# A change to a kernel

A Trainium2 kernel in Tile for eight cores. Each change is traced through the code before it is run; then its result is given, and at the end why.

## The inputs

From the reference program:

~~~python
D_MODEL = 1024
BATCH = 1
SEQ = 128
DEPTH = 1
DEC_BATCH = 1
DEC_SEQ = 1024
PAST_LEN = 128
GRID_W = 64
N_HEADS_A = 8
HEAD_K = 128
HEAD_V = 128
D_A = N_HEADS_A * HEAD_V
N_GROUPS_B = 4
GROUP_B = 128
D_B = N_GROUPS_B * GROUP_B
CHUNK = 32
EPS = 1e-6
SPLITS = (D_A, 2 * D_A, 3 * D_A, 4 * D_A, 5 * D_A, 5 * D_A + D_B, 5 * D_A + 2 * D_B,
          5 * D_A + 2 * D_B + D_MODEL)
D_IN = 5 * D_A + 2 * D_B + 2 * D_MODEL
kernel_name = "hgrn2_fnet_gated_diffusion_step"
_drawn_inputs = setup_float32
def setup_float32(seed: int = 0) -> dict:
    key = jax.random.key(0)
    ks = jax.random.split(key, 16)
    D = D_MODEL
    f32 = jnp.float32
    return {
        "x_prompt": jax.random.normal(ks[0], (BATCH, SEQ, D), f32),
        "x_sample": jax.random.normal(ks[1], (DEC_BATCH, DEC_SEQ, D), f32),
        "state_hgrn": 0.3 * jax.random.normal(ks[2], (DEC_BATCH, DEPTH, 2, N_HEADS_A, HEAD_K, HEAD_V), f32),
        "c": jax.random.normal(ks[3], (DEC_BATCH, D), f32),
        "c_ctx": jax.random.normal(ks[4], (D,), f32),
        "norm_w": 1.0 + 0.01 * jax.random.normal(ks[5], (DEPTH, D), f32),
        "w_ada": 0.5 * D ** -0.5 * jax.random.normal(ks[6], (DEPTH, D, 3 * D), f32),
        "b_ada": 0.02 * jax.random.normal(ks[7], (DEPTH, 3 * D), f32),
        "w_in": D ** -0.5 * jax.random.normal(ks[8], (DEPTH, D, D_IN), f32),
        "lb_raw": 0.5 * jax.random.normal(ks[9], (DEPTH, 2, D_A), f32),
        "gnorm_w": 1.0 + 0.01 * jax.random.normal(ks[10], (DEPTH, D_A), f32),
        "w_pa": D_A ** -0.5 * jax.random.normal(ks[11], (DEPTH, D_A, D), f32),
        "w_pb": D_B ** -0.5 * jax.random.normal(ks[12], (DEPTH, D_B, D), f32),
        "w_o": D ** -0.5 * jax.random.normal(ks[13], (DEPTH, D, D), f32),
        "final_norm_w": 1.0 + 0.01 * jax.random.normal(ks[14], (D,), f32),
    }
def setup_float32(seed=0):
    import zlib
    import numpy as np
    out = dict(_drawn_inputs(seed))
    spreads = {}
    factors = {'state_hgrn': 200.0, 'norm_w': 16.872, 'gnorm_w': 200.0, 'final_norm_w': 179.858}
    for name, (base, spread) in spreads.items():
        noise = np.random.default_rng([zlib.crc32(name.encode()), seed]).standard_normal(out[name].shape)
        drawn = base * np.exp(spread * noise) if base else spread * noise
        out[name] = __import__('jax').numpy.asarray(drawn.astype(out[name].dtype))
    for name, factor in factors.items():
        out[name] = (out[name] * factor).astype(out[name].dtype)
    return out
def setup_inputs():
    return {k: jnp.asarray(v).astype(jnp.bfloat16) for k, v in setup_float32(0).items()}
~~~

## The kernel

This version passes the check below. Lines that stand in the diff are not repeated here, as marked.

~~~python
import numpy as np
# ... lines 2 to 7 stand in the diff
AF = mybir.ActivationFunctionType
ALU = mybir.AluOpType
ALL = ("core_a", "core_b", "hbm")
EPS = 1e-6
T = 1152
NCH = 9
# ... lines 14 to 19 stand in the diff
        "gnorm_w": (None, ALL),
    }
def _tables():
    bf = ml_dtypes.bfloat16
    nf = 256
    freqs = 1.0 / (10000.0 ** (np.arange(nf, dtype=np.float64) / nf))
    def emb(n):
        a = np.arange(n, dtype=np.float64)[:, None] * freqs[None, :]
        return np.concatenate([np.sin(a), np.cos(a)], axis=-1).astype(bf)
    def dft(n, scale):
        j = np.arange(n)
        a = 2 * np.pi * ((j[:, None] * j[None, :]) % n) / n
        return (np.cos(a) * scale), (np.sin(a) * scale)
    cl, sl = dft(1024, 1 / 32.0)
    cp, sp = dft(128, 1 / np.sqrt(128.0))
    cc, sc = dft(128, 1 / np.sqrt(128.0))
    chan = np.concatenate(
        [cc.reshape(128, 2, 64), -sc.reshape(128, 2, 64)], axis=2
    ).transpose(1, 0, 2)
    s = np.arange(32)
    masks = np.zeros((6, 32, 32), np.uint8)
    masks[0] = np.eye(32)
    for i, m in enumerate((1, 2, 4, 8, 16)):
        same = (s[:, None] // (2 * m)) == (s[None, :] // (2 * m))
# ... lines 44 to 65 stand in the diff
    tab = {k: nc.inline_tensor(v, name="tab_" + k) for k, v in _tables().items()}
    y_prompt, y_sample, new_state = outs
    w_in = ins["w_in"]
    xs_d = ins["x_sample"]
    xp_d = ins["x_prompt"]
    from contextlib import ExitStack
    with ExitStack() as es:
        sb = es.enter_context(tc.sbuf_pool(name="sb", bufs=1))
# ... lines 74 to 154 stand in the diff
        nc.scalar.activation(csig[:], pc[:], AF.Sigmoid)
        csil = sb.tile([128, 8, 2], BF, name="csil")
        nc.vector.tensor_mul(
            csil[:].rearrange("p k v -> p v k"), csig[:].rearrange("p (v k) -> p v k", v=2), pc[:].rearrange("p (v k) -> p v k", v=2)
        )
        pm = bank([2, 384])
        for k in range(8):
            nc.tensor.matmul(pm[:], csil[:, k, :], wada[:, k, :], start=k == 0, stop=k == 7)
        mrow = sb.tile([2, 384], F32, name="mrow")
        nc.vector.tensor_add(mrow[:], pm[:], bada[:])
        mall = sb.tile([16, 384], F32, name="mall")
        with tc.collective(replica_groups=GROUPS, shared_outs=[mall[:]], sems=1) as cc:
            inc = cc.remote_dma_broadcast_einops(mall[:], mrow[:], remote_sem=cc.sems[0], repeat="R p c -> S (R p) c")
            cc.wait_inc(cc.sems[0], inc, acquire=[mall[:]])
        pmt = bank([128, 3, 16])
        for j in range(3):
            nc.tensor.transpose(pmt[:, j, :], mall[:, j * 128 : j * 128 + 128], identf[:])
        modt = sb.tile([128, 2, 24], F32, name="modt")
        for v in range(2):
            nc.vector.tensor_copy(
                modt[:, v, :].rearrange("p (r j) -> p j r", j=3), pmt[:].rearrange("p j (r v) -> p j r v", v=2)[:, :, :, v]
            )
        amul = sb.tile([128, 2, 8], F32, name="amul")
        for v in range(2):
# ... lines 179 to 224 stand in the diff
        qp_b = sb.tile([128, T], BF, name="qp_b")
        ksum = sb.tile([128, T], BF, name="ksum")
        za = sb.tile([128, T], BF, name="za")
# ... lines 228 to 296 stand in the diff
            kb_l, kb_r = lr(ks_b)
            if m <= 16:
                qc = wk.tile([128, T], BF, name="qc")
                kc = wk.tile([128, T], BF, name="kc")
                qc_l, qc_r = lr(qc)
                kc_l, kc_r = lr(kc)
                nc.vector.tensor_copy(qc_r, qf_r)
                nc.gpsimd.tensor_copy(qc_l, qb_l)
                nc.vector.tensor_copy(kc_l, kf_l)
                nc.scalar.copy(kc_r, kb_r)
                diag_level(li + 1, kc, qc)
            elif m == 32:
# ... lines 309 to 320 stand in the diff
            else:
# ... lines 322 to 337 stand in the diff
                        eng(
# ... lines 339 to 364 stand in the diff
                for n in range(nn):
                    nc.tensor.transpose(p[:, n, :], kk[:, (c0 + n) * 128 : (c0 + n) * 128 + 128], ident[:])
                nc.scalar.copy(kt[:, c0 : c0 + nn, :], p[:, 0:nn, :])
        stb = sb.tile([128, 2, 8, 128], BF, name="stb")
        stf = [s0[:, 0, :], s0[:, 1, :]]
# ... lines 370 to 376 stand in the diff
                n = st if d == 0 else 7 - st
# ... lines 378 to 433 stand in the diff
            p = bank([128, 512])
            for n in range(t0 // 128, (t0 + nn) // 128):
                o = p[:, n * 128 - t0 : n * 128 - t0 + 128]
                nc.tensor.matmul(o, vt[:, n, :], attf[:, n, :], start=True, stop=n == 8)
# ... lines 438 to 487 stand in the diff
            for d in range(nd):
                c0 = (d0 + d) * 128
                for k in range(8):
                    nc.tensor.matmul(po[:, d, :], wo[:, k, c0 : c0 + 128], mg[:, k, :], start=k == 0, stop=k == 7)
                q = d0 + d
                nc.vector.scalar_tensor_tensor(
                    z[:, q, 0:128], po[:, d, 0:128], modt[:, 0, 16 + q : 17 + q], xot[:, q, 0:128], op0=ALU.mult, op1=ALU.add
                )
                nc.vector.scalar_tensor_tensor(
                    z[:, q, 128:144], po[:, d, 128:144], modt[:, 1, 16 + q : 17 + q], xot[:, q, 128:144], op0=ALU.mult, op1=ALU.add
                )
        ys = cpool.tile([128, 1024], BF, name="ys")
        yp = cpool.tile([16, 1024], BF, name="yp")
        for (y, lo, n) in ((ys, 0, 128), (yp, 128, 16)):
            p = bank([128, 1024], BF)
            for k in range(8):
                nc.tensor.transpose(p[0:n, k * 128 : k * 128 + 128], z[:, k, lo : lo + n], ident[:])
            junk = wk.tile([128, 1024], BF, name="junk")
            s2 = wk.tile([128, 1], F32, name="s2")
            nc.scalar.activation(junk[0:n, :], p[0:n, :], AF.Square, accum_out=s2[0:n, :])
            s3 = wk.tile([128, 1], F32, name="s3")
            nc.vector.tensor_scalar(s3[0:n, :], s2[0:n, :], 1.0 / 1024, EPS, op0=ALU.mult, op1=ALU.add)
            nc.gpsimd.tensor_tensor(s3[0:n, :], s3[0:n, :], nhalf[0:n, 0:1], op=ALU.pow)
            nc.vector.scalar_tensor_tensor(y[:], p[0:n, :], s3[0:n, :], fnw[0:n, :], op0=ALU.mult, op1=ALU.mult)
        ysall = wpa
        ypall = wo[0:16]
        with tc.collective(replica_groups=GROUPS, shared_outs=[ysall[:], ypall], sems=2) as cc:
            i1 = cc.remote_dma_broadcast_einops(ysall[:], ys[:], remote_sem=cc.sems[0], repeat="R p f -> S p R f")
            i2 = cc.remote_dma_broadcast_einops(ypall, yp[:], remote_sem=cc.sems[1], repeat="R p f -> S p R f")
            cc.wait_inc(cc.sems[0], i1, acquire=[ysall[:]])
            cc.wait_inc(cc.sems[1], i2, acquire=[ypall])
        nc.sync.dma_start(out=y_sample[0].rearrange("(r p) f -> p r f", p=128), in_=ysall[:])
        nc.scalar.dma_start(out=y_prompt[0].rearrange("(r p) f -> p r f", p=16), in_=ypall)
~~~

## The check

Each version is built for the chip and then run in the instruction-level simulator with its race detector on. The run must end, and the outputs must be finite and agree with the reference within bounds. A version can fail by a data race, a semaphore race, a deadlock, NaN or inf, wrong values, a read of memory that it has not written, or a refusal by the build. The simulator fills memory that was never written with NaN and refuses most reads of bytes that still belong to an earlier tile. Tile gives a tile its slot at its first write; tiles of one tag take their slots in the order in which the code first writes them, while other ready work may be reordered; a deadlock over slots is found when the kernel is built. The race detector takes semaphore waits and drains, with what follows from them, as order. Queue order serves between TensorE's matmuls and transposes, except in the row-tile case below; on another engine it does not order a compute instruction's write after an earlier compute instruction's read, whatever the distance. It also counts as data races, when nothing orders them, two engines on one PSUM bank and 32-partition quadrant, reads included; two matmuls from different row tiles of one tiling mode into one bank and quadrant; and two Pool instructions in which different Q7 cores both read or both write the same 16 partitions, the cores being counted from each operand's start partition. A wait on an engine's compute instruction covers its earlier compute instructions. Most reads of SBUF or PSUM bytes last written under another tensor's name are refused, padding included.

## Change 1, to the kernel above

~~~diff
--- before.py
+++ after.py
@@ -2,6 +2,8 @@
 import ml_dtypes
 import concourse.bass as bass
 from concourse import mybir
+from concourse.libnrt import PhysicalAddress
+from concourse.replica_groups import get_dma_mask_from_physical, logical_to_physical_core_id
 BF = mybir.dt.bfloat16
 F32 = mybir.dt.float32
 U8 = mybir.dt.uint8
@@ -14,6 +16,7 @@
 GROUPS = [list(range(8))]
 def input_shard_spec():
     return {
+        "x_sample": (None, ALL, None),
         "w_ada": (None, None, ALL),
         "b_ada": (None, ALL),
         "state_hgrn": (None, None, None, ALL, None, None),
@@ -44,22 +47,47 @@
         diff = (s[:, None] // m) != (s[None, :] // m)
         masks[i + 1] = same & diff
     masks = np.tile(masks.transpose(1, 0, 2), (4, 1, 1))
-    sel = np.zeros((16, 16, 128), np.float32)
-    for r in range(16):
-        sel[r, r, :] = 1.0
+    chan = np.stack([np.concatenate([chan[e][64 * (1 - e) : 64 * (2 - e)], chan[e][64 * e : 64 * e + 64]]) for e in range(2)])
     fl = np.zeros((1024, 1040))
     fl[:, 0:513] = cl[:, 0:513]
     fl[:, 520:1032] = sl[:, 0:512]
     return {
         "posr": emb(16),
-        "posc": emb(64),
+        "posc": np.tile(emb(64), (2, 1)),
         "fl": fl.astype(bf),
         "cp": np.concatenate([cp, sp], axis=1).astype(bf),
         "chan": np.ascontiguousarray(chan).astype(bf),
         "masks": np.ascontiguousarray(masks),
+        "perm": np.eye(128)[:, [32 * (p % 4) + p // 4 for p in range(128)]].astype(bf),
         "ident": np.eye(128).astype(bf),
         "identf": np.eye(16).astype(np.float32),
     }
+def _arms(tc):
+    for arm in tc.SwitchCoreId([mybir.EngineType.Pool], n=128):
+        me = arm.logical % 8
+        phys = [logical_to_physical_core_id(arm.logical - me + r, arm.node_id_4, trn_type="TRN2") for r in range(8)]
+        yield me, [PhysicalAddress.from_phys(p) for p in phys], [get_dma_mask_from_physical(arm.pa.phys, p) for p in phys]
+def exchange(tc, cc, sem, pieces, n_eng=2):
+    for me, pa, legal in _arms(tc):
+        free = 0xFFFF
+        masks = {}
+        for r in sorted(range(8), key=lambda r: (bin(legal[r]).count("1"), (r - me) % 8)):
+            got = [1 << e for e in range(16) if legal[r] & free & (1 << e)][:n_eng]
+            assert len(got) == n_eng
+            masks[r] = sum(got)
+            free &= ~masks[r]
+        cc.remote_dma_fused(
+            [
+                bass.RemoteDMATransfer(
+                    dma_engine_mask=masks[r],
+                    pieces=[
+                        ([bass.Src(src)], [bass.Dst(dst, rid=pa[r].rid, pnc=pa[r].pnc, write_sem=sem.sem)])
+                        for src, dst in pieces(me, r)
+                    ],
+                )
+                for r in range(8)
+            ]
+        )
 def kernel(tc, ins, outs):
     nc = tc.nc
     pid = nc.partition_id()
@@ -74,81 +102,95 @@
         wk = es.enter_context(tc.sbuf_pool(name="wk", bufs=2))
         pa_cm = tc.sbuf_pool(name="pa", bufs=1)
         ap_ = pa_cm.__enter__()
-        ps = es.enter_context(tc.psum_pool(name="ps", bufs=8))
-        def bank(shape, dt=F32):
-            return ps.tile(shape, dt, tag="b", name="bank")
-        ident = sb.tile([128, 128], BF, name="ident")
-        nc.scalar.dma_start(out=ident[:], in_=tab["ident"][:, :])
-        identf = sb.tile([16, 16], F32, name="identf")
-        nc.scalar.dma_start(out=identf[:], in_=tab["identf"][:, :])
+        px_cm = tc.sbuf_pool(name="px", bufs=1)
+        px = px_cm.__enter__()
+        ps = es.enter_context(tc.psum_pool(name="ps", bufs=4))
+        def bank(shape, dt=F32, tag="s"):
+            return ps.tile(shape, dt, tag=tag, name="bank")
+        xt = sb.tile([128, 1024], BF, name="xt")
+        nc.sync.dma_start(out=xt[:], in_=xs_d[0])
         cvec = sb.tile([16, 128], BF, name="cvec")
         nc.scalar.dma_start(out=cvec[0:8, :], in_=ins["c"][0, :].rearrange("(k p) -> k p", p=128))
         nc.scalar.dma_start(out=cvec[8:16, :], in_=ins["c_ctx"][:].rearrange("(k p) -> k p", p=128))
-        wada = ap_.tile([128, 8, 384], BF, name="wada")
-        nc.scalar.dma_start(out=wada[:], in_=ins["w_ada"][0].rearrange("(k p) m -> p k m", p=128))
-        bada = sb.tile([2, 384], BF, name="bada")
-        for v in range(2):
-            nc.scalar.dma_start(out=bada[v : v + 1, :], in_=ins["b_ada"][:, :])
+        ident = sb.tile([128, 128], BF, name="ident")
+        nc.scalar.dma_start(out=ident[:], in_=tab["ident"][:, :])
         posc = sb.tile([128, 512], BF, name="posc")
-        posr = ap_.tile([128, 8, 512], BF, name="posr")
+        nc.sync.dma_start(out=posc[:], in_=tab["posc"][:, :])
+        wada = px.tile([128, 8, 384], BF, name="wada")
+        nc.sync.dma_start(out=wada[:], in_=ins["w_ada"][0].rearrange("(k p) m -> p k m", p=128))
+        rown = px.tile([128, 512], BF, name="rown")
         for h in range(2):
-            nc.sync.dma_start(out=posc[h * 64 : h * 64 + 64, :], in_=tab["posc"][:, :])
-            nc.sync.dma_start(
-                out=posr[h * 64 : h * 64 + 64, :, :],
-                in_=tab["posr"][:, :].rearrange("(i h) f -> h i f", h=2)[h : h + 1].broadcast_to([64, 8, 512]),
-            )
-        xt = ap_.tile([128, 9, 1024], BF, name="xt")
-        for i in range(8):
-            nc.sync.dma_start(out=xt[:, i, :], in_=xs_d[0, i * 128 : i * 128 + 128, :])
-        nc.sync.dma_start(out=xt[:, 8, :], in_=xp_d[0])
-        def wseg(col, n, name):
-            t = ap_.tile([128, 8, n], BF, name=name)
-            nc.sync.dma_start(out=t[:], in_=w_in[0, :, bass.ds(col, n)].rearrange("(k p) c -> p k c", p=128))
-            return t
-        w_q = wseg(pid * 128, 128, "w_q")
-        w_ff = wseg(pid * 128 + 1024, 128, "w_ff")
-        w_fb = wseg(pid * 128 + 2048, 128, "w_fb")
-        w_v = wseg(pid * 128 + 3072, 128, "w_v")
-        w_za = wseg(pid * 128 + 4096, 128, "w_za")
-        w_u = wseg((pid // 2) * 128 + 5120, 128, "w_u")
-        w_zb = wseg(pid * 64 + 5632, 64, "w_zb")
-        w_ga = wseg(pid * 128 + 6144, 128, "w_ga")
-        w_gb = wseg(pid * 128 + 7168, 128, "w_gb")
-        def col128(src, n, name, dt=BF):
-            t = sb.tile([128, n], dt, name=name)
-            nc.scalar.dma_start(out=t[:], in_=src.rearrange("(k p) -> p k", p=128))
-            return t
-        nw_b = col128(ins["norm_w"][0, :], 8, "nw_b")
-        gn_b = sb.tile([128, 1], BF, name="gn_b")
-        nc.scalar.dma_start(out=gn_b[:], in_=ins["gnorm_w"][0, :].unsqueeze(1))
-        s0 = sb.tile([128, 2, 128], BF, name="s0")
-        nc.scalar.dma_start(out=s0[:], in_=ins["state_hgrn"][0, 0, :, 0].rearrange("d c v -> c d v"))
-        masks = sb.tile([128, 6, 32], U8, name="masks")
-        nc.scalar.dma_start(out=masks[:], in_=tab["masks"][:, :, :])
-        chan = sb.tile([128, 128], BF, name="chan")
-        nc.scalar.dma_start(out=chan[:], in_=tab["chan"][bass.ds(pid % 2, 1), :, :].rearrange("a p c -> p (a c)"))
-        cp = sb.tile([128, 256], BF, name="cp")
-        nc.scalar.dma_start(out=cp[:], in_=tab["cp"][:, :])
-        xown = sb.tile([128, 1024], BF, name="xown")
-        nc.scalar.dma_start(out=xown[:], in_=xs_d[0, bass.ds(pid * 128, 128), :])
-        xpown = sb.tile([16, 1024], BF, name="xpown")
-        nc.scalar.dma_start(out=xpown[:], in_=xp_d[0, bass.ds(pid * 16, 16), :])
-        rown = sb.tile([128, 512], BF, name="rown")
-        for h in range(2):
-            nc.scalar.dma_start(
+            nc.gpsimd.dma_start(
                 out=rown[h * 64 : h * 64 + 64, :],
                 in_=tab["posr"][bass.ds(pid * 2 + h, 1), :].broadcast_to([64, 512]),
             )
-        fl = ap_.tile([128, 8, 1040], BF, name="fl")
-        nc.sync.dma_start(out=fl[:], in_=tab["fl"][:, :].rearrange("(k p) c -> p k c", p=128))
-        fnw = sb.tile([128, 1024], BF, name="fnw")
-        nc.scalar.dma_start(out=fnw[:], in_=ins["final_norm_w"][:].unsqueeze(0).broadcast_to([128, 1024]))
+        xp = px.tile([128, 1024], BF, name="xp")
+        nc.sync.dma_start(out=xp[:], in_=xp_d[0])
+        bada = sb.tile([2, 384], BF, name="bada")
+        nc.scalar.dma_start(out=bada[:], in_=ins["b_ada"][:, :].broadcast_to([2, 384]))
+        identf = sb.tile([16, 16], F32, name="identf")
+        nc.scalar.dma_start(out=identf[:], in_=tab["identf"][:, :])
+        nw_b = sb.tile([128, 8], BF, name="nw_b")
+        nc.scalar.dma_start(out=nw_b[:], in_=ins["norm_w"][0, :].rearrange("(k p) -> p k", p=128))
+        def wseg(segs, name):
+            t = ap_.tile([128, 8, 128], BF, name=name)
+            c0 = 0
+            for col, n in segs:
+                nc.sync.dma_start(
+                    out=t[:, :, c0 : c0 + n], in_=w_in[0, :, bass.ds(col, n)].rearrange("(k p) c -> p k c", p=128)
+                )
+                c0 += n
+            return t
+        w_ff = wseg([(pid * 128 + 1024, 128)], "w_ff")
+        w_fb = wseg([(pid * 128 + 2048, 128)], "w_fb")
+        w_q = wseg([(pid * 128, 128)], "w_q")
+        w_uz = wseg([(pid * 64 + 5632, 64), (pid * 64 + 5120, 64)], "w_uz")
+        w_v = wseg([(pid * 128 + 3072, 128)], "w_v")
+        masks = sb.tile([128, 6, 32], U8, name="masks")
+        nc.sync.dma_start(out=masks[:], in_=tab["masks"][:, :, :])
+        perm = sb.tile([128, 128], BF, name="perm")
+        nc.sync.dma_start(out=perm[:], in_=tab["perm"][:, :])
+        w_ga = wseg([(pid * 128 + 6144, 128)], "w_ga")
+        w_gb = wseg([(pid * 128 + 7168, 128)], "w_gb")
+        chan = sb.tile([128, 128], BF, name="chan")
+        nc.sync.dma_start(out=chan[:], in_=tab["chan"][bass.ds(pid % 2, 1), :, :].rearrange("a p c -> p (a c)"))
+        cp = sb.tile([128, 256], BF, name="cp")
+        nc.sync.dma_start(out=cp[:], in_=tab["cp"][:, :])
+        w_za = wseg([(pid * 128 + 4096, 128)], "w_za")
+        s0 = sb.tile([128, 2, 128], BF, name="s0")
+        nc.sync.dma_start(out=s0[:], in_=ins["state_hgrn"][0, 0, :, 0].rearrange("d c v -> c d v"))
+        gn_b = sb.tile([128, 1], BF, name="gn_b")
+        nc.sync.dma_start(out=gn_b[:], in_=ins["gnorm_w"][0, :].unsqueeze(1))
+        wpb = sb.tile([128, 4, 1024], BF, name="wpb")
+        nc.sync.dma_start(out=wpb[:], in_=ins["w_pb"][0].rearrange("(k p) c -> p k c", p=128))
+        wpa = sb.tile([128, 8, 1024], BF, name="wpa")
+        nc.sync.dma_start(out=wpa[:], in_=ins["w_pa"][0].rearrange("(k p) c -> p k c", p=128))
         nhalf = sb.tile([128, 9], F32, name="nhalf")
         nc.vector.memset(nhalf[:], -0.5)
         onesm = sb.tile([128, 128], BF, name="onesm")
         nc.vector.memset(onesm[:], 1.0 / 128.0)
         epsc = sb.tile([128, 1], F32, name="epsc")
         nc.vector.memset(epsc[:], EPS)
+        def normed(x, name):
+            junk = wk.tile([128, 1024], BF, name="junk")
+            ss = sb.tile([128, 1], F32, name="ss_" + name)
+            nc.scalar.activation(junk[:], x[:], AF.Square, accum_out=ss[:])
+            rstd = sb.tile([128, 1], F32, name="rstd_" + name)
+            nc.vector.tensor_scalar(rstd[:], ss[:], 1.0 / 1024, EPS, op0=ALU.mult, op1=ALU.add)
+            nc.gpsimd.tensor_tensor(rstd[:], rstd[:], nhalf[:, 0:1], op=ALU.pow)
+            xn = wk.tile([128, 1024], BF, name="xn")
+            nc.vector.tensor_scalar(xn[:], x[:], rstd[:], None, op0=ALU.mult)
+            pt = bank([128, 8, 128], BF)
+            for k in range(8):
+                nc.tensor.transpose(pt[:, k, :], xn[:, k * 128 : k * 128 + 128], ident[:])
+            return pt
+        nc.vector.tensor_add(xt[:, 512:1024], xt[:, 512:1024], posc[:])
+        nc.vector.tensor_add(xt[:, 0:512], xt[:, 0:512], rown[:])
+        pt = normed(xt, "s")
+        xg = px.tile([128, 8, 128], BF, name="xg")
+        nc.vector.tensor_copy(xg[:, 0:4], pt[:, 0:4])
+        nc.scalar.copy(xg[:, 4:8], pt[:, 4:8])
+        xall = px.tile([128, 8, 8, 128], BF, name="xall")
         pc = bank([128, 16], BF)
         nc.tensor.transpose(pc[:], cvec[:], ident[0:16, 0:16])
         csig = sb.tile([128, 16], F32, name="csig")
@@ -179,46 +221,46 @@
             nc.vector.scalar_tensor_tensor(
                 amul[:, v, :], modt[:, v, 8:16], 1.0, nw_b[:], op0=ALU.add, op1=ALU.mult
             )
+        with tc.collective(replica_groups=GROUPS, shared_outs=[xall[:]], sems=1) as cc:
+            inc = cc.remote_dma_broadcast_einops(xall[:], xg[:], remote_sem=cc.sems[0], repeat="R p k t -> S p R k t")
+            cc.wait_inc(cc.sems[0], inc, acquire=[xall[:]])
         ht = sb.tile([128, 8, T], BF, name="ht")
-        ss = sb.tile([128, 9], F32, name="ss")
-        rstd = sb.tile([128, 9], F32, name="rstd")
-        xn = xt
-        def norm_tile(i):
-            if i < 8:
-                nc.vector.tensor_add(xt[:, i, 0:512], xt[:, i, 0:512], posr[:, i, :])
-                nc.vector.tensor_add(xt[:, i, 512:1024], xt[:, i, 512:1024], posc[:])
-            junk = wk.tile([128, 1024], BF, name="junk")
-            nc.scalar.activation(junk[:], xt[:, i, :], AF.Square, accum_out=ss[:, i : i + 1])
-            nc.vector.tensor_scalar(rstd[:, i : i + 1], ss[:, i : i + 1], 1.0 / 1024, EPS, op0=ALU.mult, op1=ALU.add)
-            nc.gpsimd.tensor_tensor(rstd[:, i : i + 1], rstd[:, i : i + 1], nhalf[:, 0:1], op=ALU.pow)
-            nc.vector.tensor_scalar(xn[:, i, :], xt[:, i, :], rstd[:, i : i + 1], None, op0=ALU.mult)
-        for g, tiles in enumerate(((0, 1, 2, 3), (4, 5, 6, 7), (8,))):
-            for i in tiles:
-                norm_tile(i)
-            v = 1 if g == 2 else 0
-            n = len(tiles) * 128
-            for k in range(8):
-                pt = bank([128, 512], BF)
-                for j, i in enumerate(tiles):
-                    nc.tensor.transpose(pt[:, j * 128 : j * 128 + 128], xn[:, i, k * 128 : k * 128 + 128], ident[:])
-                nc.vector.tensor_scalar(
-                    ht[:, k, tiles[0] * 128 : tiles[0] * 128 + n],
-                    pt[:, 0:n],
-                    amul[:, v, k : k + 1],
-                    modt[:, v, k : k + 1],
-                    op0=ALU.mult,
-                    op1=ALU.add,
-                )
+        pp = normed(xp, "p")
+        for k in range(8):
+            nc.vector.tensor_scalar(
+                ht[:, k, 1024:1152], pp[:, k, :], amul[:, 1, k : k + 1], modt[:, 1, k : k + 1], op0=ALU.mult, op1=ALU.add
+            )
+        for k in range(8):
+            nc.vector.tensor_scalar(
+                ht[:, k, 0:1024].rearrange("p (r t) -> p r t", t=128),
+                xall[:, :, k, :],
+                amul[:, 0, k : k + 1],
+                modt[:, 0, k : k + 1],
+                op0=ALU.mult,
+                op1=ALU.add,
+            )
+        px_cm.__exit__(None, None, None)
+        pf_cm = tc.sbuf_pool(name="pf", bufs=1, reuse_waits="tile")
+        pf = pf_cm.__enter__()
+        fl = pf.tile([128, 8, 1040], BF, name="fl")
+        nc.sync.dma_start(out=fl[:], in_=tab["fl"][:, :].rearrange("(k p) c -> p k c", p=128))
         spans = ((0, 512), (512, 512), (1024, 128))
-        def proj(w, m, evac):
+        def proj(w, evac, perm=False):
             for t0, n in spans:
-                p = bank([128, 512])
+                p = bank([128, 512], tag="p")
                 for k in range(8):
-                    nc.tensor.matmul(p[0:m, 0:n], w[:, k, :], ht[:, k, t0 : t0 + n], start=k == 0, stop=k == 7)
-                evac(p[0:m, 0:n], t0, n)
+                    r = ht[:, k, t0 : t0 + n]
+                    o = p[:, 0:n]
+                    if perm:
+                        r = r.rearrange("p (c j s) -> p c s j", j=4, s=32)
+                        o = o.rearrange("p (c s j) -> p c s j", j=4, s=32)
+                    nc.tensor.matmul(o, w[:, k, :], r, start=k == 0, stop=k == 7)
+                evac(p[:, 0:n], t0, n)
         qs = sb.tile([128, T], BF, name="qs")
         f_f = sb.tile([128, T], F32, name="f_f")
         f_b = sb.tile([128, T], F32, name="f_b")
+        g_f = sb.tile([128, T], BF, name="g_f")
+        g_b = sb.tile([128, T], BF, name="g_b")
         ks_f = sb.tile([128, T], BF, name="ks_f")
         ks_b = sb.tile([128, T], BF, name="ks_b")
         qp_f = sb.tile([128, T], BF, name="qp_f")
@@ -228,69 +270,120 @@
         zb = sb.tile([64, T], BF, name="zb")
         ut = sb.tile([128, T], BF, name="ut")
         vt = sb.tile([128, 9, 128], BF, name="vt")
-        a2a = sb.tile([128, 8, 4, 144], BF, name="a2a")
-        nc.gpsimd.memset(a2a[64:128, :, 3, :], 0.0)
-        def a2a_view(comp, t0, n, m=128):
+        vtp = sb.tile([128, 9, 128], BF, name="vtp")
+        ya = sb.tile([128, 8, 144], BF, name="ya")
+        yb = sb.tile([64, 8, 144], BF, name="yb")
+        gates = sb.tile([128, 8, 2, 144], BF, name="gates")
+        def by_token_owner(t, t0, n):
             if t0 >= 1024:
-                return a2a[0:m, :, comp, 128:144]
+                return t[:, :, 128:144]
             s = t0 // 128
-            return a2a[0:m, s : s + n // 128, comp, 0:128]
+            return t[:, s : s + n // 128, 0:128]
         def as3(ap, t0):
             return ap.rearrange("p (s t) -> p s t", t=16 if t0 >= 1024 else 128)
         def silu_evac(dst):
             def f(p, t0, n):
-                m = p.shape[0]
                 sg = wk.tile([128, 512], BF, name="sg")
-                nc.scalar.activation(sg[0:m, 0:n], p, AF.Sigmoid)
-                nc.vector.tensor_mul(dst[0:m, t0 : t0 + n], sg[0:m, 0:n], p)
+                nc.scalar.activation(sg[:, 0:n], p, AF.Sigmoid)
+                nc.vector.tensor_mul(dst[:, t0 : t0 + n], sg[:, 0:n], p)
             return f
-        def forget_evac(f_, k_):
+        def forget_evac(f_, g_, k_):
             def f(p, t0, n):
                 nc.scalar.activation(f_[:, t0 : t0 + n], p, AF.Sigmoid)
                 nc.scalar.activation(k_[:, t0 : t0 + n], p, AF.Sigmoid, scale=-1.0)
+                nc.gpsimd.tensor_copy(g_[:, t0 : t0 + n], f_[:, t0 : t0 + n])
             return f
         def gate_evac(comp):
             def f(p, t0, n):
-                nc.scalar.activation(a2a_view(comp, t0, n), as3(p, t0), AF.Sigmoid)
+                nc.scalar.activation(by_token_owner(gates[:, :, comp, :], t0, n), as3(p, t0), AF.Sigmoid)
             return f
-        def copy_evac(dst):
-            def f(p, t0, n):
-                nc.vector.tensor_copy(dst[:, t0 : t0 + n], p)
-            return f
-        proj(w_q, 128, silu_evac(qs))
-        proj(w_ff, 128, forget_evac(f_f, ks_f))
-        proj(w_fb, 128, forget_evac(f_b, ks_b))
-        for c0 in (0, 4, 8):
-            n = min(4, 9 - c0)
-            p = bank([128, 4, 128])
-            for j in range(n):
-                for k in range(8):
-                    nc.tensor.matmul(
-                        p[:, j, :], ht[:, k, (c0 + j) * 128 : (c0 + j) * 128 + 128], w_v[:, k, :], start=k == 0, stop=k == 7
-                    )
-            nc.scalar.copy(vt[:, c0 : c0 + n, :], p[:, 0:n, :])
-        nc.vector.tensor_mul(qp_f[:], qs[:], f_f[:])
-        nc.vector.tensor_mul(qp_b[:], qs[:], f_b[:])
+        def uz_evac(p, t0, n):
+            nc.scalar.copy(ut[64:128, t0 : t0 + n], p[64:128])
+            sg = wk.tile([128, 512], BF, name="sg")
+            nc.scalar.activation(sg[0:64, 0:n], p[0:64], AF.Sigmoid)
+            nc.vector.tensor_mul(zb[:, t0 : t0 + n], sg[0:64, 0:n], p[0:64])
+        proj(w_ff, forget_evac(f_f, g_f, ks_f), True)
+        proj(w_fb, forget_evac(f_b, g_b, ks_b), True)
+        proj(w_q, silu_evac(qs), True)
+        proj(w_uz, uz_evac)
+        with tc.collective(replica_groups=GROUPS, shared_outs=[ut[0:64]], sems=1) as cc:
+            for me, pa, legal in _arms(tc):
+                r = me ^ 1
+                cc.remote_dma_fused(
+                    [
+                        bass.RemoteDMATransfer(
+                            dma_engine_mask=legal[r],
+                            srcs=[bass.Src(ut[64:128])],
+                            dsts=[bass.Dst(ut[0:64], rid=pa[r].rid, pnc=pa[r].pnc, write_sem=cc.sems[0].sem)],
+                        )
+                    ]
+                )
+            cc.wait_inc(cc.sems[0], 16, acquire=[ut[0:64]])
+        def proj_v():
+            for c0 in (0, 4, 8):
+                n = min(4, 9 - c0)
+                p = bank([128, 4, 128], tag="p")
+                for j in range(n):
+                    for k in range(8):
+                        nc.tensor.matmul(
+                            p[:, j, :], ht[:, k, (c0 + j) * 128 : (c0 + j) * 128 + 128], w_v[:, k, :], start=k == 0, stop=k == 7
+                        )
+                nc.scalar.copy(vt[:, c0 : c0 + n, :], p[:, 0:n, :])
+                p = bank([128, 4, 128], tag="p")
+                nc.tensor.matmul(p[:, 0:n, :], perm[:], vt[:, c0 : c0 + n, :], start=True, stop=True)
+                nc.scalar.copy(vtp[:, c0 : c0 + n, :], p[:, 0:n, :])
+        nc.vector.tensor_mul(qp_f[:], qs[:], g_f[:])
+        nc.vector.tensor_mul(qp_b[:], qs[:], g_b[:])
         nc.vector.tensor_add(ksum[:], ks_f[:], ks_b[:])
         attd = sb.tile([128, 9, 32], BF, name="attd")
         attf = sb.tile([128, 9, 128], BF, name="attf")
         nc.gpsimd.memset(attd[:], 0.0)
+        def blk(t, n, j):
+            return t[:, n * 128 : n * 128 + 128].rearrange("p (s j) -> p j s", j=4)[:, j, :]
+        def half(t, n, j):
+            return t[:, n * 128 : n * 128 + 128].rearrange("p (s j) -> p j s", j=4)[:, 2 * j : 2 * j + 2, :]
+        def chunk(t, n):
+            return t[:, n * 128 : n * 128 + 128].rearrange("p (s j) -> p j s", j=4)
         def diag_level(idx, kk, qq):
             p = bank([128, 9, 32])
             for n in range(NCH):
                 for j in range(4):
-                    t0 = n * 128 + j * 32
-                    nc.tensor.matmul(
-                        p[j * 32 : j * 32 + 32, n, :], kk[:, t0 : t0 + 32], qq[:, t0 : t0 + 32], start=True, stop=True
-                    )
+                    nc.tensor.matmul(p[j * 32 : j * 32 + 32, n, :], blk(kk, n, j), blk(qq, n, j), start=True, stop=True)
             nc.vector.copy_predicated(attd[:], masks[:, idx, :].unsqueeze(1).broadcast_to([128, 9, 32]), p[:])
+        fill = [proj_v, lambda: proj(w_ga, gate_evac(0)), lambda: proj(w_gb, gate_evac(1))]
         diag_level(0, ksum, qs)
         tot_f, tot_b = f_f, f_b
+        tob_f, tob_b = g_f, g_b
         for li, m in enumerate((1, 2, 4, 8, 16, 32, 64)):
             nb = T // (2 * m)
-            def lr(t):
-                v = t[:].rearrange("p (b h m) -> p b h m", h=2, m=m)
-                return v[:, :, 0, :], v[:, :, 1, :]
+            if m <= 16:
+                nbh = 16 // m
+                def lr(t):
+                    v = t[:].rearrange("p (b h i j) -> p h b i j", h=2, i=m, j=4)
+                    return v[:, 0], v[:, 1]
+                def tv(t):
+                    v = t[:].rearrange("p (b h j) -> p h b j", h=2, j=4)
+                    return v[:, 0], v[:, 1]
+                def bc(a):
+                    return a.unsqueeze(2).broadcast_to([128, 9 * nbh, m, 4])
+            elif m == 32:
+                def lr(t):
+                    v = t[:].rearrange("p (n s c h) -> p h n s c", h=2, c=2, s=32)
+                    return v[:, 0], v[:, 1]
+                def tv(t):
+                    v = t[:].rearrange("p (n c h) -> p h n c", h=2, c=2)
+                    return v[:, 0], v[:, 1]
+                def bc(a):
+                    return a.unsqueeze(2).broadcast_to([128, 9, 32, 2])
+            else:
+                def lr(t):
+                    v = t[:].rearrange("p (n s h i) -> p h n s i", h=2, i=2, s=32)
+                    return v[:, 0], v[:, 1]
+                def tv(t):
+                    v = t[:].rearrange("p (n h) -> p h n", h=2)
+                    return v[:, 0], v[:, 1]
+                def bc(a):
+                    return a.unsqueeze(2).unsqueeze(3).broadcast_to([128, 9, 32, 2])
             qf_l, qf_r = lr(qp_f)
             qb_l, qb_r = lr(qp_b)
             kf_l, kf_r = lr(ks_f)
@@ -309,12 +402,8 @@
                 p32 = bank([128, 9, 32])
                 for n in range(NCH):
                     for j in range(4):
-                        s0_ = n * 128 + j * 32
-                        t0 = n * 128 + (j ^ 1) * 32
                         kk, qq = (ks_f, qp_f) if j % 2 == 0 else (ks_b, qp_b)
-                        nc.tensor.matmul(
-                            p32[j * 32 : j * 32 + 32, n, :], kk[:, s0_ : s0_ + 32], qq[:, t0 : t0 + 32], start=True, stop=True
-                        )
+                        nc.tensor.matmul(p32[j * 32 : j * 32 + 32, n, :], blk(kk, n, j), blk(qq, n, j ^ 1), start=True, stop=True)
                 for j in range(4):
                     eng = nc.scalar.copy if j % 2 else nc.vector.tensor_copy
                     eng(attf[j * 32 : j * 32 + 32, :, (j ^ 1) * 32 : (j ^ 1) * 32 + 32], p32[j * 32 : j * 32 + 32])
@@ -322,16 +411,10 @@
                 for n0, nn in ((0, 8), (8, 1)):
                     p64 = bank([128, 8, 64])
                     for n in range(n0, n0 + nn):
-                        for j in range(2):
-                            s0_ = n * 128 + j * 64
-                            t0 = n * 128 + (j ^ 1) * 64
-                            kk, qq = (ks_f, qp_f) if j == 0 else (ks_b, qp_b)
+                        for j in range(4):
+                            kk, qq = (ks_f, qp_f) if j < 2 else (ks_b, qp_b)
                             nc.tensor.matmul(
-                                p64[j * 64 : j * 64 + 64, n - n0, :],
-                                kk[:, s0_ : s0_ + 64],
-                                qq[:, t0 : t0 + 64],
-                                start=True,
-                                stop=True,
+                                p64[j * 32 : j * 32 + 32, n - n0, :], blk(kk, n, j), half(qq, n, 1 - j // 2), start=True, stop=True
                             )
                     for j in range(2):
                         eng = nc.scalar.copy if j % 2 else nc.vector.tensor_copy
@@ -339,26 +422,80 @@
                             attf[j * 64 : j * 64 + 64, n0 : n0 + nn, (j ^ 1) * 64 : (j ^ 1) * 64 + 64],
                             p64[j * 64 : j * 64 + 64, 0:nn],
                         )
-            def tv(t):
-                v = t[:].rearrange("p (b h) -> p b h", h=2)
-                return v[:, :, 0], v[:, :, 1]
             tf_l, tf_r = tv(tot_f)
             tb_l, tb_r = tv(tot_b)
-            def bc(a):
-                return a.unsqueeze(2).broadcast_to([128, nb, m])
-            nc.vector.tensor_mul(qf_r, qf_r, bc(tf_l))
-            nc.vector.tensor_mul(qb_l, qb_l, bc(tb_r))
-            nc.vector.tensor_mul(kf_l, kf_l, bc(tf_r))
-            nc.vector.tensor_mul(kb_r, kb_r, bc(tb_l))
+            hf_l, hf_r = tv(tob_f)
+            hb_l, hb_r = tv(tob_b)
+            nc.vector.tensor_mul(qf_r, qf_r, bc(hf_l))
+            nc.vector.tensor_mul(qb_l, qb_l, bc(hb_r))
+            nc.vector.tensor_mul(kf_l, kf_l, bc(hf_r))
+            nc.vector.tensor_mul(kb_r, kb_r, bc(hb_l))
             ntf = sb.tile([128, nb], F32, name=f"totf{m}")
             ntb = sb.tile([128, nb], F32, name=f"totb{m}")
-            nc.vector.tensor_mul(ntf[:], tf_l, tf_r)
-            nc.vector.tensor_mul(ntb[:], tb_l, tb_r)
+            nsh = lambda t: t[:] if m == 64 else t[:].rearrange("p (b j) -> p b j", j=4 if m <= 16 else 2)
+            nc.gpsimd.tensor_mul(nsh(ntf), tf_l, tf_r)
+            nc.gpsimd.tensor_mul(nsh(ntb), tb_l, tb_r)
             tot_f, tot_b = ntf, ntb
+            if m < 64:
+                tob_f = sb.tile([128, nb], BF, name=f"tobf{m}")
+                tob_b = sb.tile([128, nb], BF, name=f"tobb{m}")
+                nc.scalar.copy(tob_f[:], ntf[:])
+                nc.scalar.copy(tob_b[:], ntb[:])
+            if fill and m in (1, 4, 16):
+                fill.pop(0)()
         for j in range(4):
             nc.gpsimd.tensor_copy(attf[j * 32 : j * 32 + 32, :, j * 32 : j * 32 + 32], attd[j * 32 : j * 32 + 32])
-        kt_f = sb.tile([128, 9, 128], BF, name="kt_f")
-        kt_b = sb.tile([128, 9, 128], BF, name="kt_b")
+        uc = qs[:].rearrange("p (n c) -> p n c", c=128)
+        for c0 in (0, 4, 8):
+            n = min(4, 9 - c0)
+            p = bank([128, 4, 128], tag="p")
+            for j in range(n):
+                nc.tensor.matmul(p[:, j, :], ut[:, (c0 + j) * 128 : (c0 + j) * 128 + 128], chan[:], start=True, stop=True)
+            nc.vector.tensor_copy(uc[:, c0 : c0 + n, :], p[:, 0:n, :])
+        pe_ = bank([64, 512], tag="p")
+        po_ = bank([64, 512], tag="p")
+        p5 = bank([64, 129], tag="p")
+        for i in range(8):
+            st, sp = i == 0, i == 7
+            nc.tensor.matmul(pe_[:], uc[:, i, 0:64], fl[:, i, 0:512], start=st, stop=sp)
+            nc.tensor.matmul(po_[:], uc[:, i, 64:128], fl[:, i, 520:1032], start=st, stop=sp)
+            nc.tensor.matmul(p5[:, 128:129], uc[:, i, 0:64], fl[:, i, 512:513], start=st, stop=sp)
+        nc.tensor.matmul(p5[:, 0:128], uc[:, 8, 0:64], cp[:, 0:128], start=True, stop=False)
+        nc.tensor.matmul(p5[:, 0:128], uc[:, 8, 64:128], cp[:, 128:256], start=False, stop=True)
+        osb = pf.tile([64, 512], F32, name="osb")
+        nc.scalar.copy(osb[:], po_[:])
+        yf = ksum[0:64]
+        nc.vector.tensor_add(yf[:, 0:512], pe_[:], osb[:])
+        nc.vector.tensor_sub(yf[:, 513:1024], pe_[:, 511:0:-1], osb[:, 511:0:-1])
+        nc.scalar.copy(yf[:, 512:513], p5[:, 128:129])
+        nc.scalar.copy(yf[:, 1024:1152], p5[:, 0:128])
+        for t0, n in ((0, 1024), (1024, 128)):
+            nc.vector.tensor_mul(by_token_owner(yb, t0, n), as3(zb[:, t0 : t0 + n], t0), as3(yf[:, t0 : t0 + n], t0))
+        rcg = sb.tile([128, 8, 2, 144], BF, name="rcg")
+        rcb = sb.tile([128, 4, 144], BF, name="rcb")
+        with tc.collective(replica_groups=GROUPS, shared_outs=[rcg[:], rcb[:]], sems=1) as cc:
+            exchange(
+                tc,
+                cc,
+                cc.sems[0],
+                lambda me, r: [
+                    (gates[:, r], rcg[:, me]),
+                    (yb[:, r], rcb[64 * (me % 2) : 64 * (me % 2) + 64, me // 2]),
+                ],
+            )
+            cc.wait_inc(cc.sems[0], 32, acquire=[rcg[:], rcb[:]])
+        proj(w_za, silu_evac(za))
+        pf_cm.__exit__(None, None, None)
+        pa_cm.__exit__(None, None, None)
+        cpool = es.enter_context(tc.sbuf_pool(name="pc", bufs=1, reuse_waits="tile"))
+        wo = cpool.tile([128, 8, 1024], BF, name="wo")
+        nc.sync.dma_start(out=wo[:], in_=ins["w_o"][0].rearrange("(k p) c -> p k c", p=128))
+        xpown = cpool.tile([16, 1024], BF, name="xpown")
+        nc.sync.dma_start(out=xpown[:], in_=xp_d[0, bass.ds(pid * 16, 16), :])
+        fnw = cpool.tile([128, 1024], BF, name="fnw")
+        nc.sync.dma_start(out=fnw[:], in_=ins["final_norm_w"][:].unsqueeze(0).broadcast_to([128, 1024]))
+        kt_f = g_f[:].rearrange("p (n c) -> p n c", c=128)
+        kt_b = g_b[:].rearrange("p (n c) -> p n c", c=128)
         for kk, kt in ((ks_f, kt_f), (ks_b, kt_b)):
             for c0, nn in ((0, 8), (8, 1)):
                 p = bank([128, 8, 128], BF)
@@ -370,7 +507,7 @@
         newst = sb.tile([128, 2, 128], BF, name="newst")
         for d, kt in enumerate((kt_f, kt_b)):
             p = bank([128, 128])
-            nc.tensor.matmul(p[:], kt[:, 8, :], vt[:, 8, :], start=True, stop=True)
+            nc.tensor.matmul(p[:], kt[:, 8, :], vtp[:, 8, :], start=True, stop=True)
             nc.scalar.copy(newst[:, d, :], p[:])
         for st in range(7):
             for d, kt in enumerate((kt_f, kt_b)):
@@ -378,56 +515,11 @@
                 nxt = n + 1 if d == 0 else n - 1
                 tot = tot_f if d == 0 else tot_b
                 p = bank([128, 128])
-                nc.tensor.matmul(p[:], kt[:, n, :], vt[:, n, :], start=True, stop=True)
+                nc.tensor.matmul(p[:], kt[:, n, :], vtp[:, n, :], start=True, stop=True)
                 cur = wk.tile([128, 128], F32, name=f"st{d}")
                 nc.vector.scalar_tensor_tensor(cur[:], stf[d], tot[:, n : n + 1], p[:], op0=ALU.mult, op1=ALU.add)
                 nc.gpsimd.tensor_copy(stb[:, d, nxt, :], cur[:])
                 stf[d] = cur[:]
-        stall = sb.tile([128, 8, 2, 128], BF, name="stall")
-        with tc.collective(replica_groups=GROUPS, shared_outs=[stall[:]], sems=1) as cc:
-            inc = cc.remote_dma_broadcast_einops(stall[:], newst[:], remote_sem=cc.sems[0], repeat="R p d v -> S p R d v")
-            cc.wait_inc(cc.sems[0], inc, acquire=[stall[:]])
-        for d in range(2):
-            nc.sync.dma_start(out=new_state[0, 0, d].rearrange("h c v -> c h v"), in_=stall[:, :, d, :])
-        proj(w_za, 128, silu_evac(za))
-        proj(w_u, 128, copy_evac(ut))
-        proj(w_zb, 64, silu_evac(zb))
-        proj(w_ga, 128, gate_evac(1))
-        proj(w_gb, 128, gate_evac(2))
-        uc = sb.tile([128, 9, 128], BF, name="uc")
-        for c0 in (0, 4, 8):
-            n = min(4, 9 - c0)
-            p = bank([128, 4, 128])
-            for j in range(n):
-                nc.tensor.matmul(p[:, j, :], ut[:, (c0 + j) * 128 : (c0 + j) * 128 + 128], chan[:], start=True, stop=True)
-            nc.vector.tensor_copy(uc[:, c0 : c0 + n, :], p[:, 0:n, :])
-        pe_ = bank([64, 512])
-        po_ = bank([64, 512])
-        p5 = bank([64, 129])
-        for i in range(8):
-            st, sp = i == 0, i == 7
-            nc.tensor.matmul(pe_[:], uc[:, i, 0:64], fl[:, i, 0:512], start=st, stop=sp)
-            nc.tensor.matmul(po_[:], uc[:, i, 64:128], fl[:, i, 520:1032], start=st, stop=sp)
-            nc.tensor.matmul(p5[:, 128:129], uc[:, i, 0:64], fl[:, i, 512:513], start=st, stop=sp)
-        nc.tensor.matmul(p5[:, 0:128], uc[:, 8, 0:64], cp[:, 0:128], start=True, stop=False)
-        nc.tensor.matmul(p5[:, 0:128], uc[:, 8, 64:128], cp[:, 128:256], start=False, stop=True)
-        osb = ap_.tile([64, 512], F32, name="osb")
-        nc.scalar.copy(osb[:], po_[:])
-        yf = sb.tile([64, T], BF, name="yf")
-        nc.vector.tensor_add(yf[:, 0:512], pe_[:], osb[:])
-        nc.vector.tensor_sub(yf[:, 513:1024], pe_[:, 511:0:-1], osb[:, 511:0:-1])
-        nc.scalar.copy(yf[:, 512:513], p5[:, 128:129])
-        nc.scalar.copy(yf[:, 1024:1152], p5[:, 0:128])
-        for t0, n in ((0, 1024), (1024, 128)):
-            nc.vector.tensor_mul(a2a_view(3, t0, n, 64), as3(zb[:, t0 : t0 + n], t0), as3(yf[:, t0 : t0 + n], t0))
-        pa_cm.__exit__(None, None, None)
-        cpool = es.enter_context(tc.sbuf_pool(name="pc", bufs=1, reuse_waits="tile"))
-        wpa = cpool.tile([128, 8, 1024], BF, name="wpa")
-        nc.sync.dma_start(out=wpa[:], in_=ins["w_pa"][0].rearrange("(k p) c -> p k c", p=128))
-        wpb = cpool.tile([64, 8, 1024], BF, name="wpb")
-        nc.sync.dma_start(out=wpb[:], in_=ins["w_pb"][0].rearrange("(k p) c -> p k c", p=64))
-        wo = cpool.tile([128, 8, 1024], BF, name="wo")
-        nc.sync.dma_start(out=wo[:], in_=ins["w_o"][0].rearrange("(k p) c -> p k c", p=128))
         gn = sb.tile([128, 1], F32, name="gn")
         nc.vector.tensor_copy(gn[:], gn_b[:])
         for t0, nn in spans:
@@ -438,50 +530,57 @@
                 if n < 8:
                     sf = s0[:, 0, :] if n == 0 else stb[:, 0, n, :]
                     sbw = s0[:, 1, :] if n == 7 else stb[:, 1, n, :]
-                    nc.tensor.matmul(o, sf, qp_f[:, n * 128 : n * 128 + 128], start=False, stop=False)
-                    nc.tensor.matmul(o, sbw, qp_b[:, n * 128 : n * 128 + 128], start=False, stop=True)
-            sq = wk.tile([128, 512], BF, name="sq")
+                    nc.tensor.matmul(o, sf, chunk(qp_f, n), start=False, stop=False)
+                    nc.tensor.matmul(o, sbw, chunk(qp_b, n), start=False, stop=True)
+            sq = wk.tile([128, 512], BF, name="sg")
             nc.scalar.activation(sq[:, 0:nn], p[:, 0:nn], AF.Square)
             pq = bank([128, 512])
             nc.tensor.matmul(pq[:, 0:nn], onesm[:], sq[:, 0:nn], start=True, stop=True)
             r1 = wk.tile([128, 512], F32, name="r1")
             nc.scalar.activation(r1[:, 0:nn], pq[:, 0:nn], AF.Ln, bias=epsc[:])
-            r2 = wk.tile([128, 512], F32, name="r2")
+            r2 = r1
             nc.scalar.activation(r2[:, 0:nn], r1[:, 0:nn], AF.Exp, scale=-0.5)
             o1 = wk.tile([128, 512], BF, name="o1")
             nc.vector.scalar_tensor_tensor(o1[:, 0:nn], p[:, 0:nn], gn[:], r2[:, 0:nn], op0=ALU.mult, op1=ALU.mult)
-            nc.vector.tensor_mul(a2a_view(0, t0, nn), as3(o1[:, 0:nn], t0), as3(za[:, t0 : t0 + nn], t0))
-        rc = cpool.tile([128, 8, 4, 144], BF, name="rc")
-        with tc.collective(replica_groups=GROUPS, shared_outs=[rc[:]], sems=1) as cc:
-            inc = cc.remote_dma_broadcast_einops(rc[:], a2a[:], remote_sem=cc.sems[0], rearrange="R p S c t -> S p R c t")
-            cc.wait_inc(cc.sems[0], inc, acquire=[rc[:]])
-        nc.vector.tensor_add(xown[:, 0:512], xown[:, 0:512], rown[:])
-        nc.vector.tensor_add(xown[:, 512:1024], xown[:, 512:1024], posc[:])
+            nc.vector.tensor_mul(by_token_owner(ya, t0, nn), as3(o1[:, 0:nn], t0), as3(za[:, t0 : t0 + nn], t0))
         xot = cpool.tile([128, 8, 144], BF, name="xot")
         p = bank([128, 8, 128], BF)
         for k in range(8):
-            nc.tensor.transpose(p[:, k, :], xown[:, k * 128 : k * 128 + 128], ident[:])
+            nc.tensor.transpose(p[:, k, :], xt[:, k * 128 : k * 128 + 128], ident[:])
         nc.scalar.copy(xot[:, :, 0:128], p[:])
         p = bank([128, 8, 16], BF)
         for k in range(8):
             nc.tensor.transpose(p[:, k, :], xpown[:, k * 128 : k * 128 + 128], ident[0:16, 0:16])
         nc.scalar.copy(xot[:, :, 128:144], p[:])
+        rca = sb.tile([128, 8, 144], BF, name="rca")
+        with tc.collective(replica_groups=GROUPS, shared_outs=[rca[:]], sems=1) as cc:
+            exchange(tc, cc, cc.sems[0], lambda me, r: [(ya[:, r], rca[:, me])])
+            cc.wait_inc(cc.sems[0], 16, acquire=[rca[:]])
+        stall = sb.tile([128, 8, 2, 128], BF, name="stall")
+        with tc.collective(replica_groups=GROUPS, shared_outs=[stall[:]], sems=1) as cc:
+            inc = cc.remote_dma_broadcast_einops(stall[:], newst[:], remote_sem=cc.sems[0], repeat="R p d v -> S p R d v")
+            cc.wait_inc(cc.sems[0], inc, acquire=[stall[:]])
+        for d in range(2):
+            nc.sync.dma_start(out=new_state[0, 0, d].rearrange("h c v -> c h v"), in_=stall[:, :, d, :])
         mg = cpool.tile([128, 8, 144], BF, name="mg")
+        m2 = cpool.tile([128, 8, 144], BF, name="m2")
         batches = ((0, 3), (3, 3), (6, 2))
         for d0, nd in batches:
+            pb = bank([128, 3, 144], tag="p")
+            for d in range(nd):
+                c0 = (d0 + d) * 128
+                for k in range(4):
+                    nc.tensor.matmul(pb[:, d, :], wpb[:, k, c0 : c0 + 128], rcb[:, k, :], start=k == 0, stop=k == 3)
+            nc.vector.tensor_mul(m2[:, d0 : d0 + nd], rcg[:, d0 : d0 + nd, 1, :], pb[:, 0:nd])
+        for d0, nd in batches:
             pa = bank([128, 3, 144])
-            pb = bank([128, 3, 144])
             for d in range(nd):
                 c0 = (d0 + d) * 128
                 for k in range(8):
-                    nc.tensor.matmul(pa[:, d, :], wpa[:, k, c0 : c0 + 128], rc[:, k, 0, :], start=k == 0, stop=k == 7)
-                for k in range(8):
-                    nc.tensor.matmul(pb[:, d, :], wpb[:, k, c0 : c0 + 128], rc[0:64, k, 3, :], start=k == 0, stop=k == 7)
+                    nc.tensor.matmul(pa[:, d, :], wpa[:, k, c0 : c0 + 128], rca[:, k, :], start=k == 0, stop=k == 7)
             m1 = wk.tile([128, 3, 144], BF, name="m1")
-            m2 = wk.tile([128, 3, 144], BF, name="m2")
-            nc.vector.tensor_mul(m1[:, 0:nd], rc[:, d0 : d0 + nd, 1, :], pa[:, 0:nd])
-            nc.vector.tensor_mul(m2[:, 0:nd], rc[:, d0 : d0 + nd, 2, :], pb[:, 0:nd])
-            nc.vector.tensor_add(mg[:, d0 : d0 + nd, :], m1[:, 0:nd], m2[:, 0:nd])
+            nc.vector.tensor_mul(m1[:, 0:nd], rcg[:, d0 : d0 + nd, 0, :], pa[:, 0:nd])
+            nc.vector.tensor_add(mg[:, d0 : d0 + nd, :], m1[:, 0:nd], m2[:, d0 : d0 + nd])
         z = cpool.tile([128, 8, 144], BF, name="z")
         for d0, nd in batches:
             po = bank([128, 3, 144])
~~~

### Trace

1. The hunks, in order.
   - Imports, and `x_sample` sharded over cores.
   - Tables: `chan` rows reordered, `posc` tiled, `perm` added, `sel` dropped. New helpers `_arms` and `exchange`.
   - Pools: `px` added. PSUM `ps` goes from 8 banks on one tag to tags "s" and "p" of 4 each. Loads reordered; `wpa`, `wpb` move to `sb`.
   - Own rows normed and broadcast as `xg` into `xall`; `ht` written from it; `pf` replaces `px`.
   - `proj` gets a permuted form; `w_uz` merges zb and half of u; `ut[0:64]` comes from the partner core.
   - `blk`, `half`, `chunk` added, `lr`, `tv`, `bc` rewritten for permuted storage; bf16 totals `tob_*`; projections interleaved as `fill`.
   - FFT moved up, with `uc` on `qs`, `yf` on `ksum`, `kt_*` on `g_*`. `exchange` for `rcg`/`rcb`, later `rca`. The state collective moves later; the merge splits in two.

2. Storage order. `o.rearrange("p (c s j) -> p c s j", j=4, s=32)` against `r.rearrange("p (c j s) -> p c s j", ...)` puts token 32j+s at position 4s+j. For n=512, c=4; for n=128, c=1. `blk(t, n, j)` takes positions 4s+j, which is tokens 32j..32j+31. `half(.., 1)` yields j=2,3 and then s, tokens 64..127 in natural order. `chunk` gives 0..127 in natural order. So `attf` has natural keys and queries, matching natural `vt`.

3. Do the state products match? `kt` transposes stored columns, so its partitions are in stored order. `perm[i,p]` is 1 where i = 32*(p%4)+p//4, so `perm.T @ vt` places token 32j+s on partition 4s+j. `vtp` pairs with `kt` in both the `newst` and `st` loops. Closed.

4. Scan levels by hand.
   - m=1: `lr` gives b=144, i=1, j=4; `tv(f_f)` gives b=144, j=4; `bc` is [128, 9*16, 1, 4]. Output nb=576 is viewed as (144,4).
   - m=16: nbh=1, shape [128,9,16,4]; the total is 36 = (9,4).
   - m=32: `tv` splits 36 as (n,c,h), where j = 2c+h and h=0 is the even (left) block. `lr` has the same c,h; `bc` is [128,9,32,2]; the total is 18.
   - m=64: (n,h) = 9 by 2, `lr` (n,s,h,i), [128,9,32,2]; the total is 9, indexed by `tot[:, n : n + 1]`.
   Every shape agrees. `g_f` holds f in bf16 and totals stay fp32 in `ntf`, rounded only for the multipliers. The products were already stored as bf16, so this adds roundings of the same size.

5. p64 with four column tiles: j=0,1 use `ks_f` with `half(qq, n, 1)`; j=2,3 use `ks_b` with `half(qq, n, 0)`. Outputs start at partitions 0, 32, 64, 96 with M=32. Contraction is 128 rows, so no row tiles differ. The output is [32,64] while the operand is [128,2,32]; likewise `chunk` is [128,4,32] against a [128,128] output. Counts match at 64 and 128. Whether the builder insists on equal rank is not in the printed lines, and the Trainium skill does not say; a residual doubt.

6. `uz_evac`: zb is PSUM rows 0..63, u is rows 64..127. `ut[64:128]` is written locally; `ut[0:64]` is the partner's half, written remotely and acquired before `uc` reads all 128 rows. Reordered `chan[e]` puts rows 64*(1-e) first and own rows second, matching that layout. Column offset 5120+64*pid is group pid//2, half pid%2. Closed.

7. Semaphore counts. `exchange` uses two engines per destination. For `rca`: 8 senders x 2 engines x 1 piece = 16, the wait is 16. For `rcg`/`rcb`: 8 x 2 x 2 = 32, the wait is 32. For `ut`: one sender with `legal[r]`, wait 16, which agrees if all 16 engines are legal toward me^1. The Trainium skill puts such a pair on one SEngine, but does not give the mask. Each collective has its own semaphore and one wait for the whole sum, so no wait is met by a partial set. The `len(got) == n_eng` assertion depends on unseen masks.

8. Exchange layout. `yb[:, r]` lands on `rcb[64*(me%2).., me//2]`, and `wpb` with p=128 has row 128k+p = 64*me+local. Senders 0..7 fill all four k on both halves. `rcg[:, me]` has gate a at 0 and b at 1; the merge uses 0 with `pa` and 1 with `pb`. `gates`, `ya` and `yb` are filled for columns 0..127 from the sample and 128..143 from the prompt. No unwritten bytes.

9. Space, bytes per partition, rounded to 32.
   - `sb`: up to `gn_b` 6208; `wpb`+`wpa` 24576 (30784); constants and modulation through `amul` 3904 (34688); `ht` 18432 (53120); `qs` 2304, f 9216, g, ks, qp 13824 (78464); ksum, za, zb, ut, vt, vtp, ya, yb 18432 (96896); `gates` 4608, `attd` 576, `attf` 2304 (104384); fp32 totals 9280, bf16 totals 4672 (118336); `rcg`, `rcb` 5760 (124096); `stb`, `newst`, `gn` 4640 (128736); `rca`, `stall` 6400 (135136).
   - `wk`: 14752 x 2 = 29504, giving 164640.
   - `pa`: 8 x 2048 = 16384, giving 181024.
   - `px`: 6144+1024+2048+2048+16384 = 27648, giving 208672.
   The Trainium skill gives about 208 KiB usable; about 4,100 remain. If `sq` kept a separate slot pair, 2048 more still fit. `pf` needs 18688, less than `px`; `pc` needs about 34000, less than `pa`+`px`. It fits, narrowly.

10. PSUM slots. Four "s" plus four "p" make 8 banks, and [128,8,128] bf16 is 2048 bytes. First trip: `pt`, `pc`, `pm`, `pmt` fill "s"; `pp` needs a free slot, and `pt` is released by the two `xg` copies, which wait on nothing later. `pe_`, `po_`, `p5` hold three "p" slots after the `uc` copies. In the last loops `p` and `pq` hold two "s" slots. Where a later tile of a tag is needed to free an earlier one, as `pq` is for `p`, the tiles fit its four slots together.

11. Reuse of names. `uc` over `qs`: readers `diag_level(0, ksum, qs)` and the `qp_*` multiplies come earlier in code. `yf` over `ksum`, and `kt_*` over `g_*` whose last read is m=1, are the same tensors, so Tile orders the overwrite. `fl` over `px` is a fresh tensor fully loaded before it is read. `ysall = wpa` is overwritten after its matmuls, with `shared_outs` declaring it.

12. Engine legality. Pool gets only SBUF; `g_` from `f_` and `nsh(ntf)` from totals start at partition 0, so there Q7 cores serve their own partitions. Vector instructions have at most one PSUM input: `m2` uses `rcg` and `pb`. The `xg` copies by Vector and Scalar share `pt`'s bank, and Tile serializes one tensor's bank. The removed `a2a` memset only served padding that nobody now reads.

13. Weighing. Layout, shapes, counts, slots and space all close. The riskiest new access is the read of `ut[0:64]` and `rcb` after fused remote writes; `cc.wait_inc(..., acquire=...)` closes it provided the masks have the assumed widths. Remaining doubts are the unseen mask helper, rank matching in matmul and the 4 KiB margin. None is a fault in the printed lines, so the forecast is a pass.

Verdict before the run: it passes the check (chance of passing: 73 in 100).

### Result

The version failed with a semaphore race.

~~~text
concourse.bass_interp.WorkerRaceCondition: Worker process crashed during simulation: 3 (exit code 1), 8 (exit code 1)
Worker 3 raised bass_rust.SemaphoreRace: core 1 (I-1206) increments semaphore 255:monotonic_255 from 48 to 50 and is ordered neither after Pool (I-451)'s wait for it >= 48 nor after core 1 (I-442) (incremented it to 34), core 3 (I-442) (incremented it to 36), core 6 (I-442) (incremented it to 38), core 2 (I-442) (incremented it to 40), core 0 (I-442) (incremented it to 42), core 5 (I-442) (incremented it to 44), core 7 (I-442) (incremented it to 46), core 4 (I-442) (incremented it to 48), which that wait counted: on hardware it may land first and be what that wait saw instead.
(The other workers' errors are in this exception's `raised`, and on stderr.)
~~~

## Trying a fix

The message says that core 1's I-1206 adds 2 to semaphore 255, unordered against Pool I-451's wait for 48. That wait counted one I-442 from each of eight cores, 32 to 48. No payload of `ut` has this shape, so these are likely ready signals: `mall` 16, `xall` 32, `ut` 48, with I-1206 that of `rcg`/`rcb`. The `ut` collective spans `GROUPS` but sends only to `me ^ 1`. Core 1 therefore hears from core 0 alone, which proves nothing about another pair's ready wait. A repair can give every core a message from all eight, sent after that wait, and hold the next ready signal behind it. A small broadcast inside the same collective, consumed by a write to `rcg`, supplies both. Other printed collectives already reach all eight cores.

~~~diff
--- before.py
+++ after.py
@@ -307,5 +307,6 @@
         proj(w_q, silu_evac(qs), True)
         proj(w_uz, uz_evac)
-        with tc.collective(replica_groups=GROUPS, shared_outs=[ut[0:64]], sems=1) as cc:
+        tok = sb.tile([128, 8, 16], BF, name="tok")
+        with tc.collective(replica_groups=GROUPS, shared_outs=[ut[0:64], tok[:]], sems=2) as cc:
             for me, pa, legal in _arms(tc):
                 r = me ^ 1
@@ -319,5 +320,7 @@
                     ]
                 )
+            inc = cc.remote_dma_broadcast_einops(tok[:], onesm[:, 0:16], remote_sem=cc.sems[1], repeat="R p f -> S p R f")
             cc.wait_inc(cc.sems[0], 16, acquire=[ut[0:64]])
+            cc.wait_inc(cc.sems[1], inc, acquire=[tok[:]])
         def proj_v():
             for c0 in (0, 4, 8):
@@ -474,4 +477,5 @@
         rcg = sb.tile([128, 8, 2, 144], BF, name="rcg")
         rcb = sb.tile([128, 4, 144], BF, name="rcb")
+        nc.vector.tensor_add(rcg[0:64, 0, 0, 0:16], tok[0:64, 7, :], ut[0:64, 0:16])
         with tc.collective(replica_groups=GROUPS, shared_outs=[rcg[:], rcb[:]], sems=1) as cc:
             exchange(
~~~

Each core sends `tok` after its own ready wait. The Vector add waits for `tok` from all eight and for `ut`, and the ready signal for `rcg` must follow that local write, so the increment becomes ordered. The peers then overwrite the dummy bytes. `tok` costs 256 bytes against a margin of about 4,100. Risks are a later collective whose ready signal lacks a similar order, a second semaphore slot, and an unseen fault in the engine masks. Chance of passing: 66 in 100.

The patched version deadlocked.

~~~text
concourse.bass_interp.DeadlockException: Deadlock detected!
 Core 4 deadlocked waiting for Sem105 (collective_4_88), sem=16 is_ge 32 in instruction I-4616
 Core 4 deadlocked waiting for Sem105 (collective_4_88), sem=16 is_ge 32 in instruction I-4621
~~~

### A second try, on top of the first

The semaphore race on 255 no longer shows; the run now reaches a second fault that it had hidden. Core 4 stands at two waits for `collective_4_88` to reach 32, and it holds 16. Counting the `sems` slots from zero, `mall` takes 0, `xall` 1, `ut` 2 and 3, so slot 4 is likely the `rcg`/`rcb` exchange, the only one with a written total of 32. Eight senders with two engines each give 16. The 32 also multiplied by the two pieces, but the value 16 fits one increment per engine for a whole `RemoteDMATransfer`, both pieces together. The wait has to announce 16, which is still the full sum over all senders. The `rca` exchange has one piece and already waits for 16.

~~~diff
--- before.py
+++ after.py
@@ -488,5 +488,5 @@
                 ],
             )
-            cc.wait_inc(cc.sems[0], 32, acquire=[rcg[:], rcb[:]])
+            cc.wait_inc(cc.sems[0], 16, acquire=[rcg[:], rcb[:]])
         proj(w_za, silu_evac(za))
         pf_cm.__exit__(None, None, None)
~~~

With 16 announced, the readers of `rcg` and `rcb` proceed once every sender's two engines have counted, and the count can be met. The kernel's end waits for the same total. The risk is that the 16 came from missing transfers or that an engine's increment covers only one piece, which would give a data race; later collectives and the values are also not yet proven. Chance of passing: 77 in 100.

The patched version passed the check.

The run confirms that both waits on `collective_4_88` end with 16 announced; the patched version was not run on a chip. The patch cures both faults. It keeps the pairwise `ut` transfer, and gives up 256 bytes per partition. The data of the `rcg`/`rcb` exchange needed `ut` before as well, since `yb` is computed from it. That the ready signal "must follow" the add on `rcg` is not shown: no run tried the broadcast without it.

## Why change 1 failed

The rule comes from the message: a later increment must be ordered after the wait, or after the increments that it counted. Before the change every collective sent to all eight cores, so a full count told a core that each peer had passed its ready wait.

The deadlock gives the second rule: in a fused transfer a semaphore gains one per engine for all its pieces.

On a chip the signal could land early, but nothing printed shows damage to `ut[0:64]`.

The trace in hindsight. Step 7 went wrong. It said "Each collective has its own semaphore and one wait for the whole sum, so no wait is met by a partial set", and so looked only at the data counts. For the ready signals the first half is false as well: one counter runs on from one collective to the next. Asking which cores are known to have passed the `ut` collective gives two, not eight.

Step 7 also closed the `rcg`/`rcb` wait as 8 x 2 x 2. The second run stopped on that 32, and the patched version waits for 16. The 16 that step 7 assumed for the `ut` pair held: the patched version still waits for it and passes. Step 13 called the fused waits closed, given the mask widths, although the `rcg`/`rcb` count was wrong whatever the masks.

To carry over. When a collective over eight cores is narrowed to a pairwise exchange, check that the counts each core announces still imply that all eight passed this collective's ready wait, and that something that waits for them comes before the core signals the next. A next signal that is ordered after the increments which those ready waits counted is safe too. With several pieces in one fused transfer, count the semaphore per engine, not per piece.
